# A change to a kernel

A Trainium2 kernel in raw Bass. Each change is traced through the code before it is run; then its result is given, and at the end why.

## The inputs

From the reference program:

~~~python
D_MODEL = 1024
BATCH = 1
SEQ = 1024
DEPTH = 2
DEC_BATCH = 1
DEC_SEQ = 32
PAST_LEN = 128
CHUNK = 64
N_EVEN = (DEPTH + 1) // 2
N_ODD = DEPTH // 2
PLE_DIM = 256
NORM_EPS = 1e-6
NEG_INF = -1e30
CONV_W = 4
A_WIDTH = D_MODEL // 2
A_BLOCKS = 8
A_BLK = A_WIDTH // A_BLOCKS
RG_C = 8.0
B_HEADS = 8
B_KV_HEADS = 2
B_HEAD_DIM = 64
B_GROUPS = B_HEADS // B_KV_HEADS
B_Q = B_HEADS * B_HEAD_DIM
B_KV = B_KV_HEADS * B_HEAD_DIM
WINDOW = 128
WIN_CHUNKS = WINDOW // CHUNK
L0_IN = 2 * A_WIDTH + B_Q + 2 * B_KV
L0_MIX = A_WIDTH + B_Q
C_WIDTH = D_MODEL
C_HEADS = 4
C_HEAD_DIM = C_WIDTH // C_HEADS
C_QK_BLK = 4
L1_IN = 3 * C_WIDTH + 2 * C_HEADS
D_FF = ((8 * D_MODEL + 3 * 256 - 1) // (3 * 256)) * 256
kernel_name = 'hybrid_streaming_rglru_swa_mlstm_step'
~~~

The reference program's inputs, by name, type and shape:

~~~text
x_prompt: float32 [1, 1024, 1024]
x_sample: float32 [1, 32, 1024]
cache_a_conv: float32 [1, 1, 3, 512]
state_a_h: float32 [1, 1, 512]
cache_b_k: float32 [1, 1, 128, 2, 64]
cache_b_v: float32 [1, 1, 128, 2, 64]
cache_c_conv: float32 [1, 1, 3, 1024]
state_c_C: float32 [1, 1, 4, 256, 256]
state_c_n: float32 [1, 1, 4, 256]
state_c_m: float32 [1, 1, 4]
p_prompt: float32 [2, 1, 1024, 256]
p_sample: float32 [2, 1, 32, 256]
norm_mix_g: float32 [2, 1024]
norm_ffn_g: float32 [2, 1024]
final_g: float32 [1024]
ab_w_in: float32 [1, 1024, 1792]
ab_conv_w: float32 [1, 4, 512]
ab_conv_b: float32 [1, 512]
ab_w_r: float32 [1, 8, 64, 64]
ab_b_r: float32 [1, 512]
ab_w_i: float32 [1, 8, 64, 64]
ab_b_i: float32 [1, 512]
ab_lambda: float32 [1, 512]
ab_sinks: float32 [1, 8]
ab_w_out: float32 [1, 1024, 1024]
c_w_in: float32 [1, 1024, 3080]
c_b_gate: float32 [1, 8]
c_conv_w: float32 [1, 4, 1024]
c_conv_b: float32 [1, 1024]
c_w_q: float32 [1, 256, 4, 4]
c_w_k: float32 [1, 256, 4, 4]
c_norm_g: float32 [1, 1024]
c_w_out: float32 [1, 1024, 1024]
ffn_w_in: float32 [2, 1024, 5632]
ffn_w_out: float32 [2, 2816, 1024]
ple_w_proj: float32 [2, 256, 1024]
ple_w_gate: float32 [2, 1024, 1024]
~~~

## The kernel

This version passes the check below. Parts that the changes do not touch are left out, as marked.

~~~python
from contextlib import ExitStack
import numpy as np
import concourse.bass as bass
from concourse import mybir
F32 = mybir.dt.float32
F32R = mybir.dt.float32r
ALU = mybir.AluOpType
ACT = mybir.ActivationFunctionType
AX = mybir.AxisListType
ds = bass.ds
P = 128
D = 1024
KT = D // P
TP, TS = 1024, 32
TOK = TP + TS
NT = 3
TW = TOK // NT
# ... lines 18 to 22 left out
CA = UA - 3
SA = TP + 3
HD = 64
SLOTS = 11
NQ = 9
CH = 9
H = 4
HC = 256
# ... lines 31 to 34 left out
SLOPE = [2.0 ** -(h + 1) for h in range(8)]
# ... lines 36 to 57 left out
NVEC = (_at + 7) // 8 * 8
assert B1_VO % NW in (0, 2)
class Steps:
    def __init__(self, eng, sem):
        self.eng, self.sem, self.n = eng, sem, 0
    def mark(self, ins):
        ins.then_inc(self.sem, 1)
# ... lines 65 to 67 left out
    def __call__(self, ins):
        self.mark(ins)
        self.wait()
def build(nc, I, O):
    with ExitStack() as ctx:
        base = (nc.sbuf_base + 31) // 32 * 32
        def at(name, off, shape, dt=F32):
            return nc.alloc_sbuf_tensor_at(name, shape, dt, offset=base + 4 * off, align_bytes=4)
        def sem(name):
            return ctx.enter_context(nc.semaphore(name))
        o_wh = NRAW * 1024
        o_wl = o_wh + NW * 1024
        o_xh = o_wl + NW * 1024
        XP = KT * TOK + 96
        o_xl = o_xh + XP
        o_x = o_xl + XP
        m = o_x + KT * TOK
        raw = at("raw", 0, [P, NRAW, KT * P])
        wh = at("wh", o_wh, [P, NW, KT, P], F32R)
        wl = at("wl", o_wl, [P, NW, KT, P], F32R)
        xh_flat = at("xh", o_xh, [P, XP], F32R)
        xl_flat = at("xl", o_xl, [P, XP], F32R)
        xh = xh_flat[:, 0:KT * TOK].rearrange("p (k t) -> p k t", k=KT)
        xl = xl_flat[:, 0:KT * TOK].rearrange("p (k t) -> p k t", k=KT)
        x = at("x", o_x, [P, KT, TOK])
        hh = at("hh", m, [P, 2, 2, TOK], F32R)
        hl = at("hl", m + 4224, [P, 2, 2, TOK], F32R)
        pp = at("pp", m, [P, KT, TOK])
        ph = at("ph", m + 8448, [P, 2, TOK], F32R)
        pl = at("pl", m + 10560, [P, 2, TOK], F32R)
        praw = at("praw", m + 12672, [P, 2, TOK])
        ybuf = at("ybuf", m, [P, KT, TOK])
        tmpa = at("tmpa", m + 12672, [P, 3, TW])
        tmpb = at("tmpb", m + 13728, [P, 3, TW])
        sqsum = at("sqsum", m + 11504, [P, TOK])
        rt = at("rt", m + 14784, [P, TW])
        gtmp = at("gtmp", m + 15136, [P, TW])
        rstd = at("rstd", m + 15848, [P, TOK])
        o_vecs = m + 16904
        vecs = at("vecs", o_vecs, [P, NVEC])
        ones = at("ones", o_vecs + NVEC, [P, P])
        ident = at("ident", o_vecs + NVEC + 128, [P, P])
        asmall = at("asmall", o_vecs + NVEC + 256, [P, 8, AT])
        rcol = at("rcol", o_vecs + NVEC + 256, [P, CH])
# ... lines 112 to 118 stand in the diff
        sqb_o = at("sqb_o", m + 7392, [P, 2, TW])
        sqb_g = at("sqb_g", m + 8448, [P, 2, TW])
        sig = at("sig", m + 9152, [P, 2, TW])
        prod = at("prod", m + 9856, [P, 2, TW])
        ua = at("ua", m, [P, AT, UA])
        uc = [at("uc0", m + 4248, [P, CA]), at("uc1", m + 14784, [P, CA])]
        lr1 = [at("lr1", m + 4248 + CA, [P, CA]), at("lr1b", o_x + 4 * TOK, [P, CA])]
        lr2 = at("lr2", m + 4248 + 2 * CA, [P, CA])
        lr3 = [at("lr3", m + 4248 + 3 * CA, [P, CA]), at("lr3b", o_x + 4 * TOK + CA, [P, CA])]
        lbd = at("lbd", m + 8484, [P, 2, AT, P])
        dist = at("dist", m + 9508, [P, 3, 2 * P])
        kt = at("kt", m + 10788, [P, SLOTS * P])
        vtok = at("vtok", m + 12196, [P, SLOTS, P])
        vt = at("vt", m + 13604, [P, TOK])
        lr4 = at("lr4", o_x + 4 * TOK + 2 * CA, [P, CA])
        ss = at("ss", m, [P, 2, 4, 2 * P])
        pts = at("pts", m + 2048, [P, 2, 8, P])
        sm = at("sm", m + 4352, [P, 2, 6, 4])
        ga = at("ga", o_x, [P, 4, TOK])
        qt0 = at("qt0", o_x + 4 * TOK, [P, 4, TOK])
        uu = at("uu", o_x, [P, KT, UC])
        c = o_x + KT * UC
        cbd = at("cbd", c, [P, 2, KT, P])
        sel = at("sel", c + 2048, [4, 4, P])
        arow = at("arow", c + 2560, [4, CH * P])
        cols = at("cols", c + 3712, [P, CH, 4, H])
        decay = at("decay", c + 3856, [P, CH, H])
        cmask = at("cmask", c + 3892, [P, P])
        stage = at("stage", c + 4020, [P, 2, 2 * P])
        cq = at("cq", c + 4532, [P, KT, P])
        ck = at("ck", c + 5556, [P, KT, P])
        vb = at("vb", c + 6580, [P, H, HC + 1])
# ... lines 151 to 158 left out
        assert c + 13760 <= m + 14576
# ... lines 160 to 162 left out
        ps = ctx.enter_context(nc.psum_tensor("ps", [P, 8, 512], F32))
        def bank(b, n=TW):
            return ps[:, b, 0:n]
# ... lines 166 to 173 left out
        zero_ready = sem("zero_ready")
        block_done = sem("block_done")
        acc_done = sem("acc_done")
        acc_free = sem("acc_free")
# ... lines 178 to 196 left out
        m_kept = sem("m_kept")
        m_sent = sem("m_sent")
        c_sent = sem("c_sent")
        y_sent = sem("y_sent")
        x_in = sem("x_in")
        x0a_in = sem("x0a_in")
        xt_in = [sem(f"xt_in{i}") for i in range(NT)]
        sq_ready = sem("sq_ready")
        sq_added = sem("sq_added")
        ss_done = sem("ss_done")
        rt_ready = sem("rt_ready")
        rstd_ready = sem("rstd_ready")
        xt_ready = sem("xt_ready")
        xh_ready = sem("xh_ready")
        xl_ready = sem("xl_ready")
        dve_step = sem("dve_step")
        uc_ready = sem("uc_ready")
        gate_done = sem("gate_done")
        gate_out = sem("gate_out")
        et_ready = sem("et_ready")
        iu_done = sem("iu_done")
        sq4_ready = sem("sq4_ready")
        h_ready = sem("h_ready")
        vtr_done = sem("vtr_done")
        v_ready = sem("v_ready")
        y_ready = sem("y_ready")
        yh_ready = sem("yh_ready")
        mix_low = sem("mix_low")
        fill_done = sem("fill_done")
        fill_free = sem("fill_free")
        s_done = sem("s_done")
        s_read = sem("s_read")
# ... lines 229 to 234 stand in the diff
        oh_ready = sem("oh_ready")
        pair_done = sem("pair_done")
        sil_ready = sem("sil_ready")
        h32_ready = sem("h32_ready")
        hh_ready = sem("hh_ready")
        hl_ready = sem("hl_ready")
        down_done = sem("down_done")
        down_added = sem("down_added")
        p_in = sem("p_in")
        ph_ready = sem("ph_ready")
        pl_ready = sem("pl_ready")
        sg_ready = sem("sg_ready")
        ple_added = sem("ple_added")
        x_saved = sem("x_saved")
        c_in = sem("c_in")
        fabs_ready = sem("fabs_ready")
        fexp_ready = sem("fexp_ready")
        rows_log = sem("rows_log")
        rows_ready = sem("rows_ready")
        pads_ready = sem("pads_ready")
        cols_done = sem("cols_done")
        cols_out = sem("cols_out")
        ct_ready = sem("ct_ready")
        silu_done = sem("silu_done")
        stage_out = [sem("stage_out0"), sem("stage_out1")]
        v_in = sem("v_in")
        o_in = sem("o_in")
        qk_done = sem("qk_done")
        qk_out = sem("qk_out")
        dwm_ready = sem("dwm_ready")
        dw_ready = sem("dw_ready")
        st_done = sem("st_done")
# ... lines 267 to 314 left out
        FILL_BANK = (7, 6, 5, 4) + 12 * (7,)
# ... lines 316 to 351 left out
            pe.matmul(out, whi, mlo, start=False, stop=False)
            return pe.matmul(out, wlo, mhi, start=False, stop=last)
        @block.sync
        def _(sp):
            for p, b in enumerate((0, 1, 2, 3, 4, 5, 10, 11, 12, 13, 6, 7, 8, 9)):
                sp.wait_ge(raw_free, p + 1)
                sp.dma_start(raw[:, p % NRAW, :], I["wstream"][b]).then_inc(raw_landed[p % NRAW], 16)
                if p == 3:
                    sp.dma_start(ua[:, :, 3 + TP:6 + TP], I["a_conv"]).then_inc(m0_in, 16)
                    sp.dma_start(lbd[:, :, :, :], I["lbd"]).then_inc(m0_in, 16)
                    sp.dma_start(ident[:, :], I["ident"]).then_inc(m0_in, 16)
                    sp.dma_start(kt[:, 9 * P:10 * P], I["kc"]).then_inc(m0_in, 16)
                    sp.dma_start(vtok[:, 9, :], I["vc"]).then_inc(m0_in, 16)
            for i in range(B_IN0 // NRAW, NBLK // NRAW):
                for j in range(NRAW):
                    sp.wait_ge(raw_free, NRAW * i + j + 1)
                    sp.dma_start(raw[:, j, :], I["wstream"][NRAW * i + j]).then_inc(raw_landed[j], 16)
            for tt in range(NT):
                sl = slice(tt * TW, (tt + 1) * TW)
                for k in range(0, KT, 4):
                    sp.wait_ge(xt_ready, 1 + KT * tt + k + 4)
                    sp.dma_start(O["yT"][:, k:k + 4, sl], ybuf[:, k:k + 4, sl]).then_inc(y_sent, 16)
            sp.wait_ge(y_sent, 16 * NT * 2)
        @block.gpsimd
        def _(pool):
            pool.memset(seeds[:, 0:1], 0.0).then_inc(raw_free, NRAW)
            pool.memset(seeds[:, 1:2], 0.0).then_inc(block_done, NW)
            pool.memset(seeds[:, 2:3], 0.0).then_inc(acc_free, 6)
            pool.memset(seeds[:, 3:4], 0.0).then_inc(down_added, DA)
            pool.memset(seeds[:, 4:5], 0.0).then_inc(silu_done, 2)
            for j, s_ in enumerate((rt_ready, rstd_ready, ss_done, xt_ready, xl_ready, cl_ready, num_read, cup_read,
                                    hb_ready, htr_done, ple_added)):
                pool.memset(seeds[:, 8 + j:9 + j], 0.0).then_inc(s_, 1)
# ... lines 385 to 390 stand in the diff
                     B1_GATE + 1: XLN["mix1"] + KT * 2, B1_GATE + 2: XLN["mix1"] + KT * NT}
            def mask(n):
                pool.wait_ge(ab_in, 16 * (n + 1))
                pool.tensor_tensor(dw[:, :, :], dw[:, :, :],
                                   cmask[:, :].rearrange("p (o t) -> p o t", o=1).to_broadcast([P, H, P]),
                                   ALU.add).then_inc(dwm_ready, 1)
            for b in range(NBLK):
                if b == B1_OUT + 2:
                    mask(0)
                if b == B1_OUT + NW:
                    for n in range(1, CH):
                        mask(n)
                j, r = b % NW, b % NRAW
                pool.wait_ge(raw_landed[r], 16 * (b // NRAW + 1))
                pool.wait_ge(block_done, b + 1)
                if b in later:
                    pool.wait_ge(xl_ready, 1 + later[b])
                if b == 6:
                    pool.wait_ge(uc_ready, 1)
                hi = wh[:, j, :, :].rearrange("p k c -> p (k c)")
                lo = wl[:, j, :, :].rearrange("p k c -> p (k c)")
                if b in ACT_HIGH:
                    pool.wait_ge(high_made, ACT_HIGH.index(b) + 1)
                else:
                    pool.tensor_tensor(hi, raw[:, r, :], zero, ALU.add).then_inc(hi_made, 1)
                    pool.wait_ge(hi_made, b + 1 - sum(a < b for a in ACT_HIGH))
                pool.tensor_tensor(lo, raw[:, r, :], hi.bitcast(F32), ALU.subtract).then_inc(raw_free, 1)
        def split_count(b):
            return b + 1 + NRAW
        def done_count(b):
            return b + 1 + NW
        @block.tensor
        def _(pe):
            def norm_sum(ni, tt):
                if ni == 0:
                    pe.wait_ge(in_added, added_at(tt))
                    src = sqsum_i
                else:
                    pe.wait_ge(sq_added, sums_at(ni, 12 + 4 * tt + 3))
                    src = tail_sums(ni)[0]
                pe.wait_ge(rt_ready, 1 + 3 * ni + tt // 2)
                pe.matmul(bank(6 + tt % 2), ones[:, :], src[:, tt * TW:(tt + 1) * TW],
                          start=True, stop=True).then_inc(ss_done, 1)
            def tail_phase(phase, b0, ni, xl_at=None, last_chunk=None):
                for u, (j, tt) in enumerate(TAIL[phase]):
# ... lines 436 to 443 left out
                    pe.wait_ge(acc_free, tail_free(phase, u) - 6)
                    slot = (b0 + j) % NW
                    for k in range(KT):
                        if xl_at is not None and j == 0:
                            pe.wait_ge(xl_ready, 1 + xl_at + KT * tt + k + 1)
                        mm = hilo(pe, bank(tail_bank(phase, u)), wh[:, slot, k, :], wl[:, slot, k, :],
# ... lines 450 to 455 left out
            def dense(slot, b, free, bank0, xl_at=None):
                pe.wait_ge(raw_free, split_count(b))
                for tt in range(NT):
                    pe.wait_ge(acc_free, free + tt + 1)
                    for k in range(KT):
                        if xl_at is not None:
                            pe.wait_ge(xl_ready, 1 + xl_at + KT * tt + k + 1)
                        mm = hilo(pe, bank((bank0 + tt) % 6), wh[:, slot, k, :], wl[:, slot, k, :],
# ... lines 464 to 471 left out
            def lru_gates(t):
                pe.wait_ge(uc_ready, t + 1)
                for u in range(6):
# ... lines 475 to 478 left out
                    pe.matmul(bank(6 + u % 2, 353), lbd[:, w, t, :], uc[t % 2][:, tt * 353:(tt + 1) * 353],
                              start=True, stop=True).then_inc(gate_done, 1)
            def transpose_v():
                pe.wait_ge(acc_free, in0_read(5))
                pe.wait_ge(gate_out, 18)
                for j in range(9):
# ... lines 485 to 487 left out
                    mm = pe.transpose(ps[0:n, 6 + j // 4 % 2, (j % 4) * P:(j % 4 + 1) * P], vt[:, j * P:j * P + n], ident[:, :])
# ... lines 489 to 498 left out
            def fill(f):
                if f >= 4:
                    pe.wait_ge(fill_free, f)
                if f < 8:
                    j, tt = f % 4, 1 + f // 4
                    unit(B0_IN + 10 + j, tt, bank(FILL_BANK[f])).then_inc(fill_done if tt < NT - 1 else block_done, 1)
                else:
# ... lines 506 to 510 left out
                    unit(B0_OUT + j, tt, bank(7)).then_inc(fill_done, 1)
            def scores(n):
                col, w = q_cols(n)
                kcol = n * P if n < NQ - 1 else NQ * P
                if n >= 2:
                    pe.wait_ge(fill_free, q_filled(n))
                if n >= 1:
                    pe.wait_ge(s_read, 2 * n)
                for g in range(4):
                    for kvh in range(2):
                        half = slice(kvh * HD, (kvh + 1) * HD)
                        mm = pe.matmul(ps[0:w, 2 * kvh + g // 2, (g % 2) * 256:(g % 2) * 256 + 256],
                                       qt0[half, g, col:col + w], kt[half, kcol:kcol + 2 * P], start=True, stop=True)
                        if g == 3:
                            mm.then_inc(s_done, 1)
            def transpose_p(h):
                w = q_cols(h // 2)[1]
                pe.wait_ge(p_ready, h + 1)
                if h == 0:
                    pe.wait_ge(fill_free, 4)
                else:
                    pe.wait_ge(pt_out, h)
                for g in range(4):
                    for kk in range(2):
                        j = 2 * g + kk
                        mm = pe.transpose(ps[:, 4 + j // 4, (j % 4) * P:(j % 4) * P + w],
                                          ss[0:w, h % 2, g, kk * P:(kk + 1) * P], ident[0:w, 0:w])
                mm.then_inc(pt_done, 1)
            def outputs(n):
# ... lines 540 to 546 left out
                for kk in range(2):
                    for kvh in range(2):
                        half = slice(kvh * HD, (kvh + 1) * HD)
                        mm = pe.matmul(ps[half, 6, :].rearrange("p (g t) -> p g t", g=4)[:, :, 0:w],
                                       vtok[:, vslot + kk, half],
                                       pts[:, kvh, :, :].rearrange("p (g k) t -> p g k t", k=2)[:, :, kk, 0:w],
                                       start=(kk == 0), stop=(kk == 1))
                mm.then_inc(ot_done, 1)
            def attention():
# ... lines 556 to 558 left out
                pe.wait_ge(acc_free, FREE0["in0"] + 34)
# ... lines 560 to 573 left out
            def ffn(layer, b0):
                xl_at = XLN[f"ffn{layer}"]
                c0 = FCH * layer
                def up(cx, b, slot0, first=False):
                    for f in range(2):
                        pe.wait_ge(raw_free, split_count(b + 2 * f + 1))
                        for tt in range(NT):
                            pair = 6 * cx + 3 * f + tt
                            if first and f == 0:
                                out = f"out{layer}"
                                last = max(u for u in range(18, 24) if tail_bank(out, u) in (2 * tt, 2 * tt + 1))
                                pe.wait_ge(acc_free, tail_free(out, last))
# ... lines 586 to 591 left out
                            for w in range(2):
                                slot = (slot0 + 2 * f + w) % NW
                                for k in range(KT):
                                    if first and f == 0 and w == 0:
                                        pe.wait_ge(xl_ready, 1 + xl_at + KT * tt + k + 1)
                                    mm = hilo(pe, bank(2 * tt + w), wh[:, slot, k, :], wl[:, slot, k, :],
# ... lines 598 to 603 left out
                def down(cx, b, slot0, par, pairs):
                    pe.wait_ge(hl_ready, 6 * (cx + 1))
                    for u in range(24):
# ... lines 607 to 613 left out
                        for kk in range(2):
                            wk = (mo % 4) * 2 + kk
                            mm = hilo(pe, bank(u % 8), wh[:, slot, wk, :], wl[:, slot, wk, :],
# ... lines 617 to 629 left out
            def ple(layer, b0):
                pe.wait_ge(pl_ready, 2 * (layer + 1))
                pe.wait_ge(raw_free, split_count(b0 + 1))
                for tt in range(NT):
                    for mo in range(KT):
                        u = KT * tt + mo
                        pe.wait_ge(acc_free, FREE0[f"proj{layer}"] - 6 + u + 1)
# ... lines 637 to 639 left out
                        for kk in range(2):
                            wk = (mo % 4) * 2 + kk
                            mm = hilo(pe, bank((u + OFF[f"proj{layer}"]) % 6), wh[:, slot, wk, :], wl[:, slot, wk, :],
# ... lines 643 to 650 left out
            for u, (p, tt) in enumerate(IN0):
                pe.wait_ge(acc_free, FREE0["in0"] - 6 + u + 1)
                pe.wait_ge(raw_free, split_count(B0_IN + p))
                slot = (B0_IN + p) % NW
                for k in range(KT):
                    if p == 0:
                        pe.wait_ge(xl_ready, 1 + XLN["mix0"] + KT * tt + k + 1)
                    mm = hilo(pe, bank((OFF["in0"] + u) % 6), wh[:, slot, k, :], wl[:, slot, k, :],
# ... lines 659 to 681 left out
            def rows_to_columns():
# ... lines 683 to 692 left out
                for cc in range(CH):
                    n = P if cc < CH - 1 else TS
                    mm = pe.transpose(ps[0:n, 6, 320 + 4 * cc:324 + 4 * cc], rstd[0:4, cc * P:cc * P + n], ident[0:4, 0:4])
                mm.then_inc(cols_done, 1)
            for half in range(2):
                for i in range(0, 2):
                    for pr in range(2):
# ... lines 700 to 703 left out
                        for j in range(CH):
# ... lines 705 to 707 left out
                            pe.wait_ge(acc_free, FREE0["vo1"] - 6 + 9 * pair + j + 1)
# ... lines 709 to 753 left out
            def chunk(n, last):
                def across(h):
                    if h >= 2:
                        pe.wait_ge(iq_ready, across_count(n, h - 2))
                    for dk in range(2):
                        mm = pe.matmul(bank((4, 0)[h % 2], HC + 1), cq[:, 4 * dk + h, :], cs[:, h, dk, :],
                                       start=(dk == 0), stop=(dk == 1))
                    mm.then_inc(across_done, 1)
                def within(h):
                    if h >= 2:
                        pe.wait_ge(num_read, 1 + 4 * n + h - 1)
                    pe.matmul(bank((1, 5)[h % 2], HC + 1), sw[:, h, :], vb[:, h, :], start=True, stop=True).then_inc(num_done, 1)
# ... lines 766 to 781 left out
                for u in range(8):
# ... lines 783 to 791 left out
                    pe.matmul(bank((2, 3, 0, 1)[u % 4], HC + 1), kw[:, u, :], vb[:, u // 2, :],
                              start=True, stop=True).then_inc(cup_done, 1)
            pe.wait_ge(acc_free, FREE0["vo1"] + 72)
# ... lines 795 to 810 left out
        def _(dve):
            step = Steps(dve, dve_step)
            def rstd_of(ni, tt):
                g = 3 * ni + tt
                dve.wait_ge(rt_ready, 1 + g + 1)
                dve.reciprocal(rstd[:, tt * TW:(tt + 1) * TW], rt[:, :]).then_inc(rstd_ready, 1)
# ... lines 817 to 831 left out
            def final(tt, k):
                sl = slice(tt * TW, (tt + 1) * TW)
                dve.wait_ge(rstd_ready, 1 + 3 * 4 + tt + 1)
                dve.scalar_tensor_tensor(ybuf[:, k, sl], x[:, k, sl], vec("g_fin", k), rstd[:, sl],
# ... lines 836 to 882 left out
            def out_phase(phase, b0, ni, layer):
                def add(u):
# ... lines 885 to 887 left out
                    dve.tensor_tensor(xs, bank(tail_bank(phase, u)), xs, ALU.add).then_inc(acc_free, 1)
# ... lines 889 to 895 left out
            def ffn(layer):
# ... lines 897 to 908 left out
                def hidden(cx, b, par):
                    def scale(v):
# ... lines 911 to 918 left out
                        dve.tensor_tensor(tmpa[:, v % 3, :], bank(2 * tt), rstd[:, sl], ALU.mult).then_inc(gate_scaled, 1)
                        dve.tensor_tensor(tmpb[:, v % 3, :], bank(2 * tt + 1), rstd[:, sl],
# ... lines 921 to 929 left out
                def add(cx, b, rest=None):
                    for u in range(24):
# ... lines 932 to 942 left out
                        dve.tensor_tensor(xs, bank(u % 8), xs, ALU.add).then_inc(down_added, 1)
# ... lines 944 to 954 left out
            def ple(layer, b0):
                base_h = XLN[f"ple{layer}"]
                for tt in range(NT):
                    for k in range(KT):
                        dve.wait_ge(xh_ready, base_h + KT * tt + k + 1)
                        sl = slice(tt * TW, (tt + 1) * TW)
                        dve.tensor_tensor(xl[:, k, sl], x[:, k, sl], xh[:, k, sl].bitcast(F32),
                                          ALU.subtract).then_inc(xl_ready, 1)
                free = FREE0[f"gate{layer}"]
                dve.wait_ge(acc_free, free)
                ni = 2 + 2 * layer
                clear_sums(ni)
                def add(u):
                    j, tt = TAIL[f"gate{layer}"][u]
                    sl = slice(tt * TW, (tt + 1) * TW)
                    dve.wait_ge(sg_ready, 24 * layer + u + 1)
                    dve.tensor_tensor(prod[:, u % 2, :], sig[:, u % 2, :], pp[:, j, sl], ALU.mult).then_inc(acc_free, 1)
                    dve.wait_ge(acc_free, free + u + 1)
                    dve.tensor_tensor(x[:, j, sl], prod[:, u % 2, :], x[:, j, sl], ALU.add).then_inc(ple_added, 1)
                tail_phase(ni, add)
            def log1p(z, e, q, p):
                step(dve.tensor_scalar(z, e, 2.0, None, ALU.add))
                step(dve.reciprocal(z, z))
                step(dve.tensor_tensor(z, z, e, ALU.mult))
                step(dve.tensor_tensor(q, z, z, ALU.mult))
                step(dve.tensor_scalar(p, q, 1.0 / 19.0, None, ALU.mult))
                for d in range(17, 1, -2):
                    step(dve.scalar_tensor_tensor(p, p, 1.0 / d, q, ALU.add, ALU.mult))
                step(dve.scalar_tensor_tensor(p, p, 1.0, z, ALU.add, ALU.mult))
            dve.memset(xh_flat[:, KT * TOK:XP].bitcast(F32), 0.0).then_inc(init_done, 1)
            dve.memset(xl_flat[:, KT * TOK:XP].bitcast(F32), 0.0).then_inc(init_done, 1)
            for t in range(AT):
                dve.memset(ua[:, t, 0:3], 0.0).then_inc(init_done, 1)
            dve.memset(kt[:, 0:P], 0.0).then_inc(init_done, 1)
            dve.memset(kt[:, 10 * P + TS:11 * P], 0.0).then_inc(init_done, 1)
            dve.memset(vtok[:, 0, :], 0.0).then_inc(init_done, 1)
            dve.memset(vtok[:, 10, :], 0.0).then_inc(init_done, 1)
            dve.wait_ge(vec_in, 16)
            lam, (e_, z_, q_, p_, sp8, sp4, ab, mx) = vec("lam", 0, 4), [asmall[:, j, :] for j in range(8)]
            dve.scalar_tensor_tensor(ab, lam, -1.0, lam, ALU.mult, ALU.max).then_inc(lam_abs, 1)
            def input_sum(tt):
                sl = slice(tt * TW, (tt + 1) * TW)
                for j in range(KT - 1):
                    n = KT * tt + j + 1
                    dve.wait_ge(sq_ready, n + 1)
                    if j:
                        dve.wait_ge(in_added, (KT - 1) * tt + j)
                    a = sqx[:, (KT * tt) % 12, :] if j == 0 else sqsum_i[:, sl]
                    dve.tensor_tensor(sqsum_i[:, sl], a, sqx[:, n % 12, :], ALU.add).then_inc(in_added, 1)
            def in0_out(u):
                p, tt = IN0[u]
                sl = slice(tt * TW, (tt + 1) * TW)
                if tt < NT - 1:
                    dve.wait_ge(acc_done, in0_done(u))
                else:
                    dve.wait_ge(block_done, done_count(B0_IN + p))
                if u < 12:
                    dve.wait_ge(rstd_ready, 1 + tt + 1)
                src, r = bank((OFF["in0"] + u) % 6), rstd[:, sl]
                if p < 5:
                    dst, sample, off = (ua[:, p, :], 6 + TP, 3) if p < 4 else (kt[:, :], 10 * P, P)
                    if tt < NT - 1:
                        dve.tensor_tensor(dst[:, off + tt * TW:off + (tt + 1) * TW], src, r, ALU.mult).then_inc(acc_free, 1)
                        return
                    step.mark(dve.tensor_tensor(dst[:, off + tt * TW:off + TP], src[:, 0:LAST], r[:, 0:LAST], ALU.mult))
                    if p < 4:
                        ends, r_ends = (v[:, LAST - TS:TW].rearrange("p (a t) -> p a t", a=2)[:, :, TS - 3:TS]
                                        for v in (src, r))
# ... lines 1023 to 1030 stand in the diff
            for k in range(KT):
                low(0, 0, k)
            input_sum(0)
            for k in range(KT):
                low(0, 1, k)
            dve.wait_ge(lam_exp, 1)
            log1p(z_, e_, q_, p_)
            step(dve.tensor_scalar(mx, lam, -1.0, 0.0, ALU.mult, ALU.max))
            step(dve.scalar_tensor_tensor(mx, p_, 2.0, mx, ALU.mult, ALU.add))
            dve.tensor_scalar(sp4, mx, 4.0, None, ALU.mult).then_inc(sp_ready, 1)
            dve.tensor_scalar(sp8, mx, -8.0, None, ALU.mult).then_inc(sp_ready, 1)
            rstd_of(0, 0)
            outs(0, 1)
            input_sum(1)
            outs(2, 3)
            for k in range(KT):
                low(0, 2, k)
            rstd_of(0, 1)
            input_sum(2)
            outs(4, 5, 6, 7)
            rstd_of(0, 2)
            dve.wait_ge(init_done, 2 + AT + 4)
            dve.wait_ge(m0_in, 16 * 5)
            outs(8)
            def conv(t):
                dve.wait_ge(acc_free, in0_read(t))
                step.wait()
                cv = uc[t % 2]
                step(dve.tensor_scalar(cv[:, :], ua[:, t, 0:CA], vec("a_w", t), vec("a_b", t), ALU.mult, ALU.add))
                for j in range(1, 4):
                    ins = dve.scalar_tensor_tensor(cv[:, :], ua[:, t, j:j + CA], vec("a_w", 4 * j + t), cv[:, :],
                                                   ALU.mult, ALU.add)
                    if j < 3:
                        step(ins)
                    else:
                        ins.then_inc(uc_ready, 1)
# ... lines 1067 to 1077 left out
                dve.wait_ge(et_ready, 2 * t + 2)
                step(dve.tensor_scalar(lr2[:, :], lr2[:, :], 0.5, 0.5, ALU.mult, ALU.add))
                step(dve.scalar_tensor_tensor(lr4[:, :], l1[:, :], 1.0, lr2[:, :], ALU.add, ALU.mult))
                step(dve.scalar_tensor_tensor(lr4[:, :], lr4[:, :], 2.0, lr2[:, :], ALU.subtract, ALU.mult))
                outs(*between[t][1])
                dve.wait_ge(sq4_ready, t + 1)
                step(dve.scalar_tensor_tensor(l1[:, :], l1[:, :], 1.0, lr4[:, :], ALU.subtract, ALU.mult))
                step(dve.scalar_tensor_tensor(lr2[:, :], uc[t % 2][:, :], -1.0, lr4[:, :], ALU.mult, ALU.mult))
                dve.wait_ge(iu_done, t + 1)
                step(dve.tensor_tensor(lr2[:, :], lr2[:, :], l3[:, :], ALU.mult))
                step(dve.tensor_tensor_scan(ua[:, t, 0:TP], l1[:, 0:TP], lr2[:, 0:TP], 0.0, ALU.mult, ALU.add))
                dve.tensor_tensor_scan(ua[:, t, SA:CA], l1[:, SA:CA], lr2[:, SA:CA], vec("h0", t),
                                       ALU.mult, ALU.add).then_inc(h_ready, 1)
                outs(*between[t][2])
            dve.wait_ge(h_ready, AT)
            outs(27)
            for t in range(AT):
                if t == 2:
                    outs(28, 29)
                dve.wait_ge(gelu_done, t + 1)
                step.mark(dve.tensor_tensor(ga[:, t, 0:TP], ua[:, t, 0:TP], ga[:, t, 0:TP], ALU.mult))
                dve.tensor_tensor(ga[:, t, TP:TOK], ua[:, t, SA:CA], ga[:, t, TP:TOK], ALU.mult).then_inc(y_ready, 1)
            step.wait()
            dve.wait_ge(y_ready, AT)
            outs(30, 31, 32, 33)
            dve.wait_ge(ah_kept, 2)
            dve.wait_ge(dist_in, 16)
            def biased(h):
                n, kvh = h // 2, h % 2
                w = q_cols(n)[1]
                var = 0 if n == 0 else 2 if n == NQ - 1 else 1
                dve.wait_ge(s_done, h + 1)
                if h >= 2:
# ... lines 1111 to 1118 stand in the diff
                        ins.then_inc(s_read, 1)
            def maxima(h):
                kvh, w = h % 2, q_cols(h // 2)[1]
                sink = vecs[0:w, VEC["sink"] + 4 * kvh:VEC["sink"] + 4 * kvh + 4]
# ... lines 1123 to 1129 stand in the diff
            def shares(h):
                kvh, w = h % 2, q_cols(h // 2)[1]
                r = [sm[0:w, kvh, j, :] for j in range(6)]
                dve.wait_ge(exp_done, h + 1)
                step(dve.tensor_tensor(r[4], r[4], r[3], ALU.add))
                step(dve.reciprocal(r[5], r[4]))
                dve.tensor_tensor(ss[0:w, kvh, :, :], ss[0:w, kvh, :, :],
                                  r[5].rearrange("p (g o) -> p g o", o=1).to_broadcast([w, 4, 2 * P]),
                                  ALU.mult).then_inc(p_ready, 1)
            def out_low(n):
                col, w = q_cols(n)
                dve.wait_ge(oh_ready, n + 1)
                ov = ps[:, 6, :].rearrange("p (g t) -> p g t", g=4)[:, :, 0:w]
                dve.tensor_tensor(xl[:, 4:8, col:col + w], ov, xh[:, 4:8, col:col + w].bitcast(F32),
                                  ALU.subtract).then_inc(mix_low, 1)
            def y_low(tt):
                sl = slice(tt * TW, (tt + 1) * TW)
                dve.wait_ge(yh_ready, tt + 1)
                dve.tensor_tensor(xl[:, 0:4, sl], ga[:, :, sl], xh[:, 0:4, sl].bitcast(F32),
                                  ALU.subtract).then_inc(mix_low, 1)
            def first_out_low():
                dve.wait_ge(yh_ready, NT + 1)
                dve.tensor_tensor(xl[:, 4:8, 0:3 * P], qt0[:, :, 0:3 * P], xh[:, 4:8, 0:3 * P].bitcast(F32),
                                  ALU.subtract).then_inc(mix_low, 1)
            def fill_add(f):
                j, tt = TAIL["out0"][f - 8]
                dve.wait_ge(fill_done, 4 + f - 8 + 1)
                if f == 8:
                    dve.wait_ge(x_in, 16)
                xs = x[:, j, tt * TW:(tt + 1) * TW]
                dve.tensor_tensor(xs, bank(7), xs, ALU.add).then_inc(fill_free, 1)
            def fill_out(f):
                j, tt = f % 4, 1 + f // 4
                sl = slice(tt * TW, (tt + 1) * TW)
                if tt < NT - 1:
# ... lines 1165 to 1171 stand in the diff
            fill_out(0)
            biased(0)
            maxima(0)
            fill_out(1)
            biased(1)
            maxima(1)
            fill_out(2)
            shares(0)
            fill_out(3)
            shares(1)
            for n in range(NQ):
                a, b = 2 * n + 2, 2 * n + 3
                if n + 1 < NQ:
                    biased(a)
                    maxima(a)
                    biased(b)
                filled(FILL_A.get(n))
                if n + 1 < NQ:
                    maxima(b)
                    shares(a)
                if n < NT:
                    y_low(n)
                if n == 3:
                    first_out_low()
                filled(FILL_B.get(n))
                if n in LOW_O and n < NQ - 1:
                    out_low(n)
                if n + 1 < NQ:
                    shares(b)
            out_low(NQ - 1)
            dve.wait_ge(x_in, 16 * 2)
            out_phase("out0", B0_OUT, 1, 0)
            ffn(0)
# ... lines 1205 to 1212 left out
            for tt in range(NT):
# ... lines 1214 to 1216 left out
                dve.tensor_tensor(gtmp[0:36, :], ps[0:36, (OFF["g1"] + tt) % 6, 0:TW], rstd[0:36, sl],
                                  ALU.mult).then_inc(acc_free, 1)
                dve.wait_ge(acc_free, FREE0["g1"] + tt + 1)
# ... lines 1220 to 1225 left out
            dve.wait_ge(acc_free, FREE0["g1"] + 3)
# ... lines 1227 to 1251 left out
            dve.wait_ge(acc_free, FREE0["u1"] + 24)
            for a, col, tok in ((0, TP, TP - 3), (1, 3 + TOK, TOK - 3)):
                dve.tensor_tensor(ctail[:, :, a, :], uu[:, :, col:col + 3],
                                  rstd[:, tok:tok + 3].rearrange("p (o t) -> p o t", o=1).to_broadcast([P, KT, 3]),
# ... lines 1256 to 1260 left out
            for i in range(0, KT // 2):
                for j in range(2):
# ... lines 1263 to 1269 left out
                    step.mark(dve.tensor_tensor(uu[:, n, 3:3 + TP], uu[:, n, 3:3 + TP], rstd[:, 0:TP], ALU.mult))
                    step(dve.tensor_tensor(uu[:, n, 6 + TP:6 + TOK], uu[:, n, 6 + TP:6 + TOK], rstd[:, TP:TOK],
                                           ALU.mult))
                    step(dve.tensor_scalar(cv, uv(0), cvec("c_w", 0), cvec("c_b", 0), ALU.mult, ALU.add))
                    for o in range(1, 4):
                        ins = dve.scalar_tensor_tensor(cv, uv(o), cvec("c_w", 8 * o), cv, ALU.mult, ALU.add)
                        if o < 3:
                            step(ins)
                        else:
                            ins.then_inc(ct_ready, 1)
# ... lines 1280 to 1288 left out
            def out_low(n):
                col, width = chunk_cols(n)
                for t in range(KT):
                    if t % 4 == 0:
                        dve.wait_ge(ch_ready, 2 * n + t // 4 + 1)
                    ins = dve.scalar_tensor_tensor(xl[:, t, ds(col, width)],
                                                   ps[:, 6 + t // 4, (t % 4) * P:(t % 4) * P + width], vec("c_g", t),
                                                   xh[:, t, ds(col, width)].bitcast(F32), ALU.mult, ALU.subtract)
                    if t % 4 < 3:
                        step.mark(ins)
                    else:
                        ins.then_inc(cl_ready, 1)
            def update(n, u):
                dve.wait_ge(cup_done, 8 * n + u + 1)
                csv = cs[:, u // 2, u % 2, :]
                src = bank((2, 3, 0, 1)[u % 4], HC + 1)
                if n == 1:
                    dve.wait_ge(c_sent, 16 * 4)
                    dve.tensor_copy(csv, src).then_inc(cup_read, 1)
                else:
                    dve.scalar_tensor_tensor(csv, csv, decay_col(TAKEN[n], u // 2), src,
# ... lines 1310 to 1316 left out
            def chunk(n, last, nxt):
                def numerator(h):
                    dve.wait_ge(num_done, 4 * n + h + 1)
                    if n == 1:
                        dve.tensor_copy(iq[:, h, :], bank((1, 5)[h % 2], HC + 1)).then_inc(num_read, 1)
                    else:
                        dve.wait_ge(iq_ready, across_count(n, h))
                        dve.tensor_tensor(iq[:, h, :], bank((1, 5)[h % 2], HC + 1), iq[:, h, :],
# ... lines 1325 to 1348 left out
                for h in range(H):
                    ins = dve.scalar_tensor_tensor(hb[:, h, :], iq[:, h, 0:HC], st[:, 36 + h:37 + h],
                                                   ob[:, h, :], ALU.mult, ALU.mult)
                    if h < H - 1:
                        step.mark(ins)
                    else:
                        ins.then_inc(ob_read, 1)
# ... lines 1356 to 1382 left out
        def _(act):
# ... lines 1384 to 1389 left out
            def root(ni, tt):
# ... lines 1391 to 1393 left out
                act.activation(rt[:, :], bank(6 + tt % 2), ACT.Sqrt, bias=vec("eps"), scale=1.0 / D).then_inc(rt_ready, 1)
# ... lines 1395 to 1410 left out
            def input_norm():
# ... lines 1412 to 1430 left out
                act.dma_start(dist[:, :, :], I["dist"]).then_inc(dist_in, 16)
# ... lines 1432 to 1458 left out
            def out_phase(phase, ni, layer):
                for u in range(24):
                    if u < SKIP[phase]:
                        square(ni, u, fill_free, 8 + u + 1)
                    else:
                        square(ni, u, acc_free, tail_free(phase, u))
# ... lines 1465 to 1491 left out
            def ple(layer, b0):
                act.wait_ge(down_added, DA + 24 * FCH * (layer + 1))
                off = OFF[f"proj{layer}"]
                for tt in range(NT):
# ... lines 1496 to 1498 left out
                    for mo in range(KT):
# ... lines 1500 to 1504 left out
                        act.activation(pp[:, mo, sl], bank((u + off) % 6), ACT.Copy).then_inc(acc_free, 1)
                phase, ni = f"gate{layer}", 2 + 2 * layer
                for u, (j, tt) in enumerate(TAIL[phase]):
# ... lines 1508 to 1511 left out
                    act.wait_ge(acc_free, FREE0[phase] + u - 1)
                    act.activation(sig[:, u % 2, :], bank(tail_bank(phase, u)), ACT.Sigmoid).then_inc(sg_ready, 1)
# ... lines 1514 to 1537 left out
            def gelu(t):
                act.wait_ge(acc_free, in0_read(6 + t))
                act.activation(ga[:, t, :], ga[:, t, :], ACT.Gelu_apprx_tanh).then_inc(gelu_done, 1)
            def gates(t):
# ... lines 1542 to 1544 left out
                for u in range(6):
                    act.wait_ge(gate_done, 6 * t + u + 1)
                    dst, b = ((lr1, "b_r"), (lr3, "b_i"))[u // 3]
                    sl = slice((u % 3) * 353, (u % 3 + 1) * 353)
                    act.activation(dst[t % 2][:, sl], bank(6 + u % 2, 353), ACT.Sigmoid,
# ... lines 1550 to 1578 left out
            act.wait_ge(acc_free, in0_read(5))
# ... lines 1580 to 1584 left out
            act.dma_start(O["v_o"], vt[:, TOK - P - TS:TOK]).then_inc(kv_sent, 16)
# ... lines 1586 to 1595 left out
            def exps(h):
                kvh, w = h % 2, q_cols(h // 2)[1]
                act.wait_ge(nm_ready, h + 1)
                act.activation(sm[0:w, kvh, 3, :], sm[0:w, kvh, 2, :], ACT.Exp)
                for g in range(4):
                    ins = act.activation(ss[0:w, kvh, g, :], ss[0:w, kvh, g, :], ACT.Exp, bias=sm[0:w, kvh, 1, g:g + 1],
                                         scale=0.125, accum_out=sm[0:w, kvh, 4, g:g + 1])
                ins.then_inc(exp_done, 1)
            def copy_p(h):
# ... lines 1605 to 1608 left out
                src = ps[:, 4:6, :].rearrange("p b q -> p (b q)")
                if w == P:
                    act.activation(pts[:, h % 2, :, :].rearrange("p a q -> p (a q)"), src, ACT.Copy).then_inc(pt_out, 1)
                else:
                    act.activation(pts[:, h % 2, :, 0:w], src.rearrange("p (a q) -> p a q", q=P)[:, :, 0:w],
                                   ACT.Copy).then_inc(pt_out, 1)
            def out_high(n):
                col, w = q_cols(n)
                act.wait_ge(ot_done, n + 1)
                src = ps[:, 6, :].rearrange("p (g t) -> p g t", g=4)[:, :, 0:w]
                dst = xh[:, 4:8, col:col + w] if n in LOW_O else qt0[:, :, col:col + w]
                act.activation(dst, src, ACT.Copy).then_inc(oh_ready, 1)
            def y_high(tt):
                sl = slice(tt * TW, (tt + 1) * TW)
                act.activation(xh[:, 0:4, sl], ga[:, :, sl], ACT.Copy).then_inc(yh_ready, 1)
            exps(0)
            exps(1)
            for n in range(NQ):
                copy_p(2 * n)
                copy_p(2 * n + 1)
                if n == 3:
# ... lines 1630 to 1632 left out
                    act.activation(xh[:, 4:8, 0:3 * P], qt0[:, :, 0:3 * P], ACT.Copy).then_inc(yh_ready, 1)
# ... lines 1634 to 1639 left out
                if n < NT:
                    act.wait_ge(y_ready, AT)
                    if n > 0:
                        act.wait_ge(fill_free, 4 * n)
# ... lines 1644 to 1661 left out
            def u_out(n, j):
                for tt in range(NT):
                    unit_wait(tt, DONE0["u1"] + 2 * n + tt + 1, B1_U + n)
                    src = bank((OFF["u1"] + 3 * j + tt) % 6)
                    dst = uu[:, ds(n, 1), :].rearrange("p a t -> p (a t)")
                    if tt < NT - 1:
                        act.activation(dst[:, 3 + tt * TW:3 + (tt + 1) * TW], src, ACT.Copy).then_inc(acc_free, 1)
                    else:
                        act.activation(dst[:, 3 + tt * TW:3 + TP], src[:, 0:LAST], ACT.Copy)
                        act.activation(dst[:, 6 + TP:6 + TOK], src[:, LAST:TW], ACT.Copy).then_inc(acc_free, 1)
# ... lines 1672 to 1686 left out
            act.wait_ge(acc_free, FREE0["u1"] + 24)
# ... lines 1688 to 1707 left out
            def vo_out(pair, pr, it, func, j):
# ... lines 1709 to 1714 left out
                act.activation(stage[:, u % 2, :], ps[:, (u + OFF["vo1"]) % 6, 0:2 * P], func,
                               scale=rcol[:, j:j + 1]).then_inc(acc_free, 1)
                act.wait_ge(acc_free, FREE0["vo1"] + CH * pair + j + 1)
# ... lines 1718 to 1732 left out
            def keys_queries(n):
                for w, (dst, sc, b0) in enumerate(((ck, HC ** -0.5, 2), (cq, 1.0, 0))):
                    act.wait_ge(qk_done, 2 * n + w + 1)
                    act.activation(dst[:, :, :].rearrange("p a t -> p (a t)"),
                                   ps[:, b0:b0 + 2, :].rearrange("p b t -> p (b t)"),
                                   ACT.Copy, scale=sc).then_inc(qk_out, 1)
            def powers(n):
                act.wait_ge(dwm_ready, n + 1)
                for h in range(H):
                    ins = act.activation(dw[:, h, :], dw[:, h, :], ACT.Exp,
                                         bias=cols[:, ds(TAKEN[n], 1), 0, h:h + 1].rearrange("p a h -> p (a h)"))
                ins.then_inc(dw_ready, 1)
# ... lines 1745 to 1749 left out
            def out_high(n):
                col, width = chunk_cols(n)
                act.wait_ge(htr_done, 1 + n + 1)
                for t in range(KT):
                    ins = act.activation(xh[:, t, ds(col, width)], ps[:, 6 + t // 4, (t % 4) * P:(t % 4) * P + width],
                                         ACT.Copy, scale=vec("c_g", t))
                    if t % 4 == 3:
                        ins.then_inc(ch_ready, 1)
# ... lines 1758 to 1760 left out
            def chunk(n, last, nxt):
                if n > 0:
                    act.wait_ge(ob_read, n)
                for h in range(H):
                    if n != 1:
                        act.wait_ge(across_done, across_count(n, h))
                        act.activation(iq[:, h, :], bank((4, 0)[h % 2], HC + 1), ACT.Copy,
# ... lines 1768 to 1794 left out
            act.wait_ge(acc_free, FREE0["vo1"] + 72)
# ... lines 1796 to 1834 left out
def kernel(x_prompt, x_sample, cache_a_conv, state_a_h, cache_b_k, cache_b_v, cache_c_conv, state_c_C, state_c_n,
# ... lines 1836 to 1849 left out
    q = q.reshape(D, 2, 4, HD).transpose(0, 2, 1, 3).reshape(D, 512)
    wo = np.asarray(ab_w_out[0])
    wo = np.concatenate([wo[:512], wo[512:].reshape(2, 4, HD, D).transpose(1, 0, 2, 3).reshape(512, D)])
# ... lines 1853 to 1871 left out
    assert a["wstream"].shape[0] == NBLK
    vecs = np.zeros((P, NVEC), f)
# ... lines 1874 to 1909 left out
    seen = (back >= 0) & (back <= 2)
    d = np.abs(qi - kj).astype(f)
    far = f(1e30)
    a["dist"] = np.stack([np.where(seen & (kj >= 0), d, far), np.where(seen, d, far), np.where(kj < TS, d, far)],
# ... lines 1914 to 1918 left out
    ins = {n: nc.dram_tensor(n, v.shape, F32, kind="ExternalInput").ap() for n, v in a.items()}
    outs = {n: nc.dram_tensor(n, s, F32, kind="ExternalOutput").ap() for n, s in _OUT.items()}
    build(nc, ins, outs)
# ... lines 1922 to 1931 left out
    for j in range(2):
        rows_ = slice(0, P) if j == 0 else slice(P, P + TS)
        out.append([a_conv[j][None, None], a_h[j][None, None], kk[rows_].reshape(1, 1, -1, 2, HD),
                    vv[rows_].reshape(1, 1, -1, 2, HD), c_conv[j][None, None], cc[j], cn[j], m[j].reshape(1, 1, H)])
    return tuple([y[:TP][None], y[TP:][None]] + out[0] + out[1])
~~~

## The check

Each version is built for the chip and then run in the instruction-level simulator with its race detector on. The run must end, and the outputs must be finite and agree with the reference within bounds. A version can fail by a data race, a semaphore race, a deadlock, NaN or inf, wrong values, a read of memory that it has not written, or a refusal by the build. The simulator fills memory that was never written with NaN and refuses most reads of bytes that still belong to an earlier tile.

## Change 1, to the kernel above

~~~diff
--- before.py
+++ after.py
@@ -112,7 +112,8 @@
         seeds = at("seeds", o_vecs + NVEC + 288, [P, 24])
         atail = at("atail", o_vecs + NVEC + 312, [P, AT, 2, 3])
         ctail = at("ctail", o_vecs + NVEC + 336, [P, KT, 2, 3])
-        assert NVEC + 336 + 48 <= 536
+        qscale = at("qscale", o_vecs + NVEC + 384, [P, 4])
+        assert NVEC + 384 + 4 <= 536
         sqx = at("sqx", m + 4248, [P, 12, TW])
         sqsum_i = at("sqsum_i", m + 9508, [P, TOK])
         sqsum_o = at("sqsum_o", m + 6336, [P, TOK])
@@ -229,6 +230,7 @@
         nm_ready = sem("nm_ready")
         exp_done = sem("exp_done")
         p_ready = sem("p_ready")
+        qscale_ready = sem("qscale_ready")
         pt_done = sem("pt_done")
         pt_out = sem("pt_out")
         ot_done = sem("ot_done")
@@ -385,6 +387,10 @@
             for j in range(2):
                 pool.memset(seeds[:, 20 + j:21 + j], 0.0).then_inc(stage_out[j], 16)
             pool.memset(seeds[:, 6:7], 0.0).then_inc(zero_ready, 1)
+            for g in range(4):
+                for kvh in range(2):
+                    pool.memset(qscale[kvh * HD:(kvh + 1) * HD, g:g + 1],
+                                -0.125 / SLOPE[4 * kvh + g]).then_inc(qscale_ready, 1)
             zero = seeds[:, 6:7].to_broadcast([P, KT * P])
             pool.wait_ge(zero_ready, 1)
             later = {B0_FFN + 2: XLN["ffn0"] + KT * NT, B1_FFN + 2: XLN["ffn1"] + KT * NT,
@@ -1023,8 +1029,13 @@
                         dve.tensor_tensor(atail[:, p, :, :], ends, r_ends, ALU.mult).then_inc(aconv_kept, 1)
                     dve.tensor_tensor(dst[:, sample:sample + TS], src[:, LAST:TW], r[:, LAST:TW], ALU.mult).then_inc(acc_free, 1)
                 else:
-                    dst = vt[:, sl] if p == 5 else ga[:, p - 6, sl] if p < 10 else qt0[:, p - 10, sl]
-                    dve.tensor_tensor(dst, src, r, ALU.mult).then_inc(acc_free, 1)
+                    if p < 10:
+                        dst = vt[:, sl] if p == 5 else ga[:, p - 6, sl]
+                        dve.tensor_tensor(dst, src, r, ALU.mult).then_inc(acc_free, 1)
+                    else:
+                        dve.wait_ge(qscale_ready, 8)
+                        dve.scalar_tensor_tensor(qt0[:, p - 10, sl], src, qscale[:, p - 10:p - 9], r,
+                                                 ALU.mult, ALU.mult).then_inc(acc_free, 1)
             def outs(*units):
                 for u in units:
                     in0_out(u)
@@ -1111,8 +1122,8 @@
                     dve.wait_ge(pt_done, h - 1)
                 for g in range(4):
                     sps = ps[0:w, 2 * kvh + g // 2, (g % 2) * 256:(g % 2) * 256 + 256]
-                    ins = dve.scalar_tensor_tensor(ss[0:w, kvh, g, :], dist[0:w, var, :], -8.0 * SLOPE[4 * kvh + g],
-                                                   sps, ALU.mult, ALU.add)
+                    ins = dve.tensor_tensor_reduce(ss[0:w, kvh, g, :], dist[0:w, var, :], sps, -8.0 * SLOPE[4 * kvh + g],
+                                                   -3.0e38, ALU.add, ALU.max, sm[0:w, kvh, 0, g:g + 1])
                     if g < 3:
                         step.mark(ins)
                     else:
@@ -1123,7 +1134,6 @@
                 step.wait()
                 dve.wait_ge(s_read, h + 1)
                 r = [sm[0:w, kvh, j, :] for j in range(6)]
-                step(dve.tensor_reduce(r[0], ss[0:w, kvh, :, :], AX.X, ALU.max))
                 step(dve.scalar_tensor_tensor(r[0], r[0], 0.125, sink, ALU.mult, ALU.max))
                 step(dve.tensor_scalar(r[1], r[0], -1.0, None, ALU.mult))
                 dve.tensor_tensor(r[2], sink, r[0], ALU.subtract).then_inc(nm_ready, 1)
@@ -1165,7 +1175,8 @@
                     dve.wait_ge(fill_done, f + 1)
                 else:
                     dve.wait_ge(block_done, done_count(B0_IN + 10 + j))
-                dve.tensor_tensor(qt0[:, j, sl], bank(FILL_BANK[f]), rstd[:, sl], ALU.mult).then_inc(fill_free, 1)
+                dve.scalar_tensor_tensor(qt0[:, j, sl], bank(FILL_BANK[f]), qscale[:, j:j + 1], rstd[:, sl],
+                                         ALU.mult, ALU.mult).then_inc(fill_free, 1)
             def filled(f):
                 if f is not None:
                     (fill_out if f < 8 else fill_add)(f)
~~~

### Trace

1. The hunks, in order.
- a. New SBUF tensor `qscale` [128, 4] at word `o_vecs + NVEC + 384`; the assert becomes `NVEC + 384 + 4 <= 536`.
- b. New semaphore `qscale_ready`.
- c. GpSimd: eight memsets of `qscale[kvh*64:(kvh+1)*64, g:g+1]`, each +1 on `qscale_ready`.
- d. `in0_out`, p >= 10: wait on `qscale_ready` >= 8, then `scalar_tensor_tensor` from PSUM into `qt0`.
- e. `biased`: `tensor_tensor_reduce` writes `ss` and the new target `sm[0:w, kvh, 0, g:g+1]`.
- f. `maxima`: the `tensor_reduce` into `r[0]` and its `step` are removed.
- g. `fill_out`: multiplies by `qscale[:, j:j+1]`, with no wait of its own.

2. Space (a). `ctail` starts at +336 and holds 8·2·3 = 48 words, ending at +384, so `qscale` overlaps nothing printed. The new assert needs NVEC <= 148; the old one allowed 152. NVEC is a multiple of 8, so 152 would trip it and 144 would not. The lines that form `_at` are left out, so this stays undecided.

3. The memsets (c). Each covers 64 partitions from partition 0 or 64, one fp32 column, in SBUF. The eight regions are disjoint and cover all of [128, 4]. Only these eight increment `qscale_ready`, so 8 means that all have completed. The neighbour `pool.wait_ge(zero_ready, 1)` still counts only the `seeds[:, 6:7]` memset. No wait precedes the eight, so no cycle can include them.

4. First read of `qscale` (d, g). Does `fill_out` read it unordered? `fill(f)` for f < 8 produces blocks `10 + j` at `tt = 1 + f // 4`, that is tt = 1, 2 for j = 0..3. The eight fills leave tt = 0 of p = 10..13 to `in0_out`: 14·3 − 8 = 34 units, which agrees with `FREE0["in0"] + 34` and with the last call `outs(30, 31, 32, 33)`. `IN0` itself is left out. The DVE executes `dve.wait_ge(qscale_ready, 8)` in those four units, all of which come before `fill_out(0)` in its program. The wait holds the DVE stream, so `fill_out(0..7)` issue after it has passed. That line closes the question.

5. Operands of (d, g). One tensor input is PSUM (`src` or `bank(FILL_BANK[f])`), the other is SBUF `rstd`, and the scalar is an fp32 [128, 1] SBUF pointer. All start at partition 0. The Trainium skill, "PSUM — Partial Sum Buffer", allows one tensor input from PSUM and does not count pointer scalars. The increments on `acc_free` and `fill_free` stay one per call. In `scores`, `qt0[half, g, ...]` has kvh on partitions `kvh*64..` and head group g on the second index, the same layout as `qscale[kvh half, g]`, with head 4·kvh + g.

6. Is `qt0` used later under the assumption that it is unscaled q? `out_high` overwrites `qt0[:, :, col:col + w]` with attention output for n outside `LOW_O`, and `first_out_low` reads that output over columns 0:384. Those bytes are rewritten from bank 6 and carry no factor. The only printed reader of q itself is the matmul in `scores`.

7. Values (d, e, g). Old: ss = dist·(−8·slope) + q·k. New PSUM score: q·k·(−0.125/slope). The semantics of `tensor_tensor_reduce` are not printed and the Trainium skill does not say; by its argument list (out, in0, in1, scale, initial, op0, op1, accumulator) it reads as out = (dist + sps)·scale with a max over out.
- Head 0: slope 0.5, qscale −0.25, scale −4: (dist − 0.25·qk)·(−4) = −4·dist + qk.
- Head 3: slope 1/16, qscale −2, scale −0.5: −0.5·dist + qk.
- Head 7: slope 2^-8, qscale −32, scale −1/32: −dist/32 + qk.
All factors are powers of two, so the rounding equals that of the old sum. A masked entry is 1e30·(−4) = −4e30 at worst, finite and above the initial −3.0e38, which lies inside fp32 range. If the max were taken before the scale, `r[0]` would be about 1e30 and the softmax would break; nothing printed shows that order. The operands are SBUF `dist`, PSUM `sps`, and an fp32 [w, 1] accumulator in SBUF from partition 0.

8. Read after write on `sm[.., 0, :]`. `biased(h)` marks g = 0..2 on `dve_step` and puts g = 3 on `s_read`. `maxima(h)` keeps `step.wait()` and `dve.wait_ge(s_read, h + 1)` ahead of its first read of `r[0]`. For h = 0: `s_read` >= 1; h = 9: >= 10; h = 17 (NQ = 9): >= 18. All four columns are written for rows 0:w, with the same w (128, and presumably 32 at n = 8) that `maxima` reads. The skill notes that the accumulator output is a second instruction; where the builder attaches `then_inc` is not printed. The removed `step` only guarded the removed reduce, and the two waits above cover the same read.

9. Write after read on `sm[.., kvh, 0, :]`. The write moves earlier, from `maxima(h)` to `biased(h)`. The last reader of the old value is `dve.tensor_tensor(r[2], sink, r[0], ALU.subtract).then_inc(nm_ready, 1)` in `maxima(h-2)`, which has no `step` wait. Is it ordered before `biased(h)`? For h >= 2, `biased` runs `dve.wait_ge(pt_done, h - 1)`. That count needs `transpose_p(h-2)`, which waits for `p_ready` >= h − 1 from `shares(h-2)`, which waits for `exp_done` >= h − 1, whose `exps` waits for `nm_ready` >= h − 1.
- h = 2: `pt_done` 1 ← `p_ready` 1 ← `exp_done` 1 ← `nm_ready` 1, from `maxima(0)`.
- h = 9: all at 8, from `maxima(7)`.
- h = 17: all at 16, from `maxima(15)`.
The chain is complete. ScalarE reads rows 1 and 2 and writes rows 3 and 4 of `sm`; row 0 is not among them.

10. First writes of `sm`, h = 0 and 1. `sm` occupies words m+4352..m+4400, inside `uc0` (from m+4248) and `sqx`. Are the earlier users finished? DVE reads `uc[t % 2]` under `step`. PE reads it in `lru_gates`, whose results pass through `gates(t)` to `et_ready` and `iu_done`, which the DVE waits on for every t before `dve.wait_ge(h_ready, AT)`. `sqx` was consumed by `input_sum`, each tile of which feeds `rstd_of(0, 0..2)` earlier in the DVE program. Between the new write point and the old one stand only `step.wait()` and the `s_read` wait, both on DVE's own increments, so no cross-engine order is lost.

11. Counts. `s_read`, `nm_ready`, `acc_free` and `fill_free` keep their increments, and `Steps` counts its own marks, so no wait target shifts. One semaphore is added; the skill gives 256 per NeuronCore, and the total cannot be formed from the printed lines.

12. Weighing. No fault follows from the printed lines. The open points are outside them: the value of NVEC against 148, the builder's acceptance of `tensor_tensor_reduce` with add and max, and the place of the scale relative to the max. Of these a build refusal would come first, wrong values or NaN second; none is shown. The riskiest new access is the accumulator write to `sm[0:w, kvh, 0, g:g+1]` in `biased`, closed on the write side by `dve.wait_ge(pt_done, h - 1)` and on the read side by `step.wait()` with `dve.wait_ge(s_read, h + 1)`. The version is expected to pass.

Verdict before the run: it passes the check (chance of passing: 66 in 100).

### Result

The version failed with a data race.

~~~text
RaceCondition: Serialization hazard (Pool instruction with Q7 core 4 writing SBUF partitions 64-79 then Pool instruction with Q7 core 0 writing SBUF partitions 64-79): the earlier instruction is Pool instruction #23 and engine Pool is only synchronized with Pool instructions through #4 when the current instruction issues; two Q7 cores both reading, or both writing, the same 16 SBUF partitions at the same time can corrupt data and hang the Pool engine (seen on trn2 hardware). Make the Pool engine wait for the earlier instruction's completion before it issues the current one.
Earlier instruction:
I-583 :  PL Memset out=[dt.float32@seeds_73_set+6:[[24, 128], [1, 1]]] mode=Const constant=0  update:S[zero_ready]++1
Current instruction:
I-585 :  PL Memset out=[dt.float32@qscale_76_set+256:[[4, 64], [1, 1]]] mode=Const constant=3229614080  update:S[qscale_ready]++1
~~~

## Trying a fix

The earlier instruction, Pool #23 (I-583), is the 128-partition memset of `seeds[:, 6:7]`; core 4 writes partitions 64-79. The current one, I-585, is the `qscale` memset with g = 0, kvh = 1. It starts at partition 64, and cores are counted from there, so core 0 writes 64-79. Pool is synchronized only through #4, because `pool.wait_ge(zero_ready, 1)` stands after the eight memsets. The line that set this off is `pool.memset(qscale[kvh * HD:(kvh + 1) * HD, g:g + 1],`. Its kvh = 1 writes also lack a completion wait before the full-height `pool.tensor_tensor` calls, the same slip on the other side. A repair can order both sides or leave Pool. Filling `qscale` on the DVE removes both pairs at once, and the DVE is its only reader.

~~~diff
--- before.py
+++ after.py
@@ -388,8 +388,4 @@
                 pool.memset(seeds[:, 20 + j:21 + j], 0.0).then_inc(stage_out[j], 16)
             pool.memset(seeds[:, 6:7], 0.0).then_inc(zero_ready, 1)
-            for g in range(4):
-                for kvh in range(2):
-                    pool.memset(qscale[kvh * HD:(kvh + 1) * HD, g:g + 1],
-                                -0.125 / SLOPE[4 * kvh + g]).then_inc(qscale_ready, 1)
             zero = seeds[:, 6:7].to_broadcast([P, KT * P])
             pool.wait_ge(zero_ready, 1)
@@ -988,4 +984,8 @@
                     step(dve.scalar_tensor_tensor(p, p, 1.0 / d, q, ALU.add, ALU.mult))
                 step(dve.scalar_tensor_tensor(p, p, 1.0, z, ALU.add, ALU.mult))
+            for g in range(4):
+                for kvh in range(2):
+                    dve.memset(qscale[kvh * HD:(kvh + 1) * HD, g:g + 1],
+                               -0.125 / SLOPE[4 * kvh + g]).then_inc(qscale_ready, 1)
             dve.memset(xh_flat[:, KT * TOK:XP].bitcast(F32), 0.0).then_inc(init_done, 1)
             dve.memset(xl_flat[:, KT * TOK:XP].bitcast(F32), 0.0).then_inc(init_done, 1)
~~~

With no partition-64 start left in Pool's set-up, its cores keep one mapping there. The eight DVE memsets are disjoint, precede every wait, and still give `qscale_ready` the 8 that `in0_out` awaits before its first read; `init_done` is unchanged. The remaining risk is a second fault hidden so far: the order of scale and max in `tensor_tensor_reduce`, or its accumulator write against the next read. Allocation evidently passed the build, so the patch itself brings little risk. Chance of passing: 74 in 100.

The patched version passed the check.

The run confirms that filling `qscale` on the DVE cures the fault; the patched version was not run on a chip. The change's arithmetic is kept, and only the place of the eight memsets on Pool is given up. Keeping them there with completion waits on both sides would likely do too, but no run tested that. No run tested alone the second pair, with the Pool `tensor_tensor` calls.

## Why change 1 failed

The rule comes from the message: two Q7 cores must not both read, or both write, the same 16 partitions at once, even at different bytes. The Trainium skill, "GPSIMD Engine Reference", agrees that consecutive Pool instructions are no barrier between cores.

The `seeds` memsets were safe in the passing kernel because all start at partition 0, so each partition keeps one core. On trn2, such a meeting has been seen to corrupt data and hang the engine; whether the cores meet depends on timing, and this version was not run on a chip.

The trace in hindsight. Step 3 went wrong. It recorded "Each covers 64 partitions from partition 0 or 64" and "The eight regions are disjoint", and took disjoint bytes as enough. It looked at the neighbour `pool.wait_ge(zero_ready, 1)` only for its count, and read "No wait precedes the eight" only as freedom from deadlock.

The printed code showed the risk: the other printed Pool memsets and tensor operations all start at partition 0. The kvh = 1 memsets are the first to start at 64, and only the kvh = 0 memset of partitions 0-63 stands between the first of them and an unwaited full-width write. The step never asked which Q7 core serves such a write.

Step 12 also went wrong: its sentence "No fault follows from the printed lines" is false, since the two Pool memsets and the missing wait between them are printed. It called the accumulator write to `sm` the riskiest new access and left the Pool memsets out of its weighing. The code behind its open points (NVEC, `tensor_tensor_reduce`) is the same in the patched version, which passed, so none of them was a fault that the check finds.

To carry over. The Q7 cores are counted from the start partition of the operand. When a change adds a Pool compute instruction whose operand starts at another partition than its neighbours' operands, ask whether two different cores read, or write, the same 16 partitions. If they do, look for a completion wait between the two instructions, even where the bytes are disjoint.
